# A change to a kernel

A Trainium2 kernel in raw Bass. Each change is traced through the code before it is run; then its result is given, and at the end why.

## The inputs

From the reference program:

~~~python
D_MODEL = 1024
BATCH = 1
SEQ = 256
DEPTH = 2
MEM_LEN = 256
MIX_WIDTH = D_MODEL
HG_WIDTH = MIX_WIDTH // 2
HG_HEADS = 4
HG_DK = HG_WIDTH // HG_HEADS
HG_DV = HG_WIDTH // HG_HEADS
HG_CHUNK = 64
ATT_WIDTH = MIX_WIDTH - HG_WIDTH
ATT_HEADS = 8
ATT_DH = ATT_WIDTH // ATT_HEADS
DILATED_PATTERNS = ((128, 1), (512, 4), (2048, 16))
ROPE_THETA = 10000.0
X_HEADS = 4
X_DH = D_MODEL // X_HEADS
N_GROUPS = 4
EXPERTS_PER_GROUP = 4
N_EXPERTS = N_GROUPS * EXPERTS_PER_GROUP
TOP_K_IN_GROUP = 2
EXPERT_FF = 512
NORM_EPS = 1e-6
IN_PROJ_WIDTH = 4 * HG_WIDTH + 3 * ATT_WIDTH
IN_SPLITS = (HG_WIDTH, 2 * HG_WIDTH, 3 * HG_WIDTH, 4 * HG_WIDTH,
             4 * HG_WIDTH + ATT_WIDTH, 4 * HG_WIDTH + 2 * ATT_WIDTH)
kernel_name = 'hybrid_hgrn2_dilated_attn_hmoe'
F32 = jnp.float32
_drawn_inputs = setup_inputs
def setup_inputs(seed: int = 0) -> dict:
    key = jax.random.key(seed)
    ks = jax.random.split(key, 24)
    def w(k, shape, fan_in):
        return jax.random.normal(k, shape, F32) * (fan_in ** -0.5)
    def gain(k, shape):
        return 1.0 + 0.02 * jax.random.normal(k, shape, F32)
    return {
        'x': jax.random.normal(ks[0], (BATCH, SEQ, D_MODEL), F32),
        'mem': jax.random.normal(ks[1], (BATCH, MEM_LEN, D_MODEL), F32),
        'positions': (jnp.arange(SEQ, dtype=jnp.int32)[None, :]
                      + jax.random.randint(ks[2], (BATCH, 1), 0, 4096, dtype=jnp.int32)),
        'norm_mix': gain(ks[3], (DEPTH, D_MODEL)),
        'w_in': w(ks[4], (DEPTH, D_MODEL, IN_PROJ_WIDTH), D_MODEL),
        'hg_lower_bounds': 1.0 + 0.1 * jax.random.normal(ks[5], (DEPTH, HG_WIDTH), F32),
        'hg_out_norm': gain(ks[6], (DEPTH, HG_WIDTH)),
        'w_out': w(ks[7], (DEPTH, MIX_WIDTH, D_MODEL), MIX_WIDTH),
        'norm_cross': gain(ks[8], (DEPTH, D_MODEL)),
        'norm_mem': gain(ks[9], (DEPTH, D_MODEL)),
        'wq_x': w(ks[10], (DEPTH, D_MODEL, D_MODEL), D_MODEL),
        'wkv_x': w(ks[11], (DEPTH, D_MODEL, 2 * D_MODEL), D_MODEL),
        'wo_x': w(ks[12], (DEPTH, D_MODEL, D_MODEL), D_MODEL),
        'norm_ffn': gain(ks[13], (DEPTH, D_MODEL)),
        'w_router_group': w(ks[14], (DEPTH, D_MODEL, N_GROUPS), D_MODEL),
        'w_router_expert': w(ks[15], (DEPTH, D_MODEL, N_EXPERTS), D_MODEL),
        'w_gate': w(ks[16], (DEPTH, N_EXPERTS, D_MODEL, EXPERT_FF), D_MODEL),
        'w_up': w(ks[17], (DEPTH, N_EXPERTS, D_MODEL, EXPERT_FF), D_MODEL),
        'w_down': w(ks[18], (DEPTH, N_EXPERTS, EXPERT_FF, D_MODEL), EXPERT_FF),
        'norm_final': gain(ks[19], (D_MODEL,)),
    }
def setup_inputs(seed=0):
    import zlib
    import numpy as np
    out = dict(_drawn_inputs(seed))
    spreads = {}
    factors = {'norm_cross': 4.041, 'norm_mem': 3.051, 'norm_final': 2.844}
    for name, (base, spread) in spreads.items():
        noise = np.random.default_rng([zlib.crc32(name.encode()), seed]).standard_normal(out[name].shape)
        drawn = base * np.exp(spread * noise) if base else spread * noise
        out[name] = __import__('jax').numpy.asarray(drawn.astype(out[name].dtype))
    for name, factor in factors.items():
        out[name] = (out[name] * factor).astype(out[name].dtype)
    return out
~~~

## The kernel

This version passes the check below. Parts that the changes do not touch are left out, as marked.

~~~python
from contextlib import ExitStack
import numpy as np
import concourse.bass as bass
from concourse import mybir
P = 128
ALU = mybir.AluOpType
ACT = mybir.ActivationFunctionType
F32 = mybir.dt.float32
I32 = mybir.dt.int32
AX = mybir.AxisListType.X
D = 1024
C = D // P
T = 256
M = T // P
DEPTH = 2
HG_HEADS = 4
ATT_HEADS = 8
DH = 64
X_HEADS = 4
X_DH = D // X_HEADS
N_GROUPS = 4
N_EXPERTS = 16
FF = 512
W = 512
NEG = -1.0e30
EPS = 1e-6
ROPE_THETA = 10000.0
SLOTS = 6
UNITS = ["hf", "hq", "hi", "aq", "ak", "av", "hg", "k0", "k1", "v0", "v1", "o0", "o1", "q0", "q1", "p0", "p1", "router"]
MIX_ROUNDS = len(UNITS) // SLOTS
PAIRS = N_EXPERTS // 2
ROUNDS = MIX_ROUNDS + PAIRS
# ... lines 33 to 56 left out
JOBS = job_list()
NAMES = [n for n, _ in JOBS]
NJ = len(JOBS)
EMPTIER = dict(JOBS)
NTH = {n: sum(w == EMPTIER[n] for _, w in JOBS[:i + 1]) for i, (n, _) in enumerate(JOBS)}
EMPTIED = {w: sum(x == w for _, x in JOBS) for w in "AD"}
LAST_USE = {"hf": "hf1", "hq": "hq1", "hi": "hi1", "aq": "aq1", "ak": "ak1", "av": "av1", "hg": "hg1",
            "k0": "kv1", "k1": "kv3", "v0": "kv5", "v1": "kv7", "o0": "wo01", "o1": "wo11",
            "q0": "qx1", "q1": "qx3", "p0": "ox01", "p1": "ox11", "router": "rt"}
SCORES = [(0, (0, 2, 4, 6)), (0, (1, 3, 5, 7)), (1, (0, 2)), (1, (1, 3)), (1, (4, 6)), (1, (5, 7))]
MOE_JOBS = 20
MOE_FREE = {0: 12, 1: 12, 2: 14, 3: 14, 4: 20, 5: 20}
DVE_LINKS = 136
DVE_PAIR_LINKS = 8 + 4
POOL_LINKS = 5
class Chain:
    def __init__(self, eng, sem):
        self.eng, self.sem, self.base, self.n = eng, sem, 0, 0
    def link(self, ins):
        self.n += 1
        ins.then_inc(self.sem, 1)
        self.eng.wait_ge(self.sem, self.base + self.n)
    def enter(self, base):
        self.base, self.n = base, 0
def trunk(nc, x_in, mem_in, pos_in, inv_in, gains_in, lb_in, og_in, w_in, w_out, wq, wkv, wo, w_router,
          w_gate, w_up, w_down, nf_in, out):
    ctx = ExitStack()
    with ctx:
        def sb(name, shape, dt=F32):
            return ctx.enter_context(nc.sbuf_tensor(name, shape, dt))
        def sem(name):
            return ctx.enter_context(nc.semaphore(name))
# ... lines 89 to 98 left out
        S = sb("S", [P, M, HG_HEADS, P])
        PT = sb("PT", [P, 3, ATT_HEADS, P])
        S01 = PT[:, 2, 0:HG_HEADS, :]
        KT = sb("KT", [P, 8, T])
# ... lines 103 to 107 left out
        ident = sb("ident", [P, P])
        gains = sb("gains", [P, DEPTH, 40])
        cur = sb("cur", [P, 40])
        og = sb("og", [P, W])
# ... lines 112 to 117 left out
        Q = work[:, 0, :].rearrange("p (a t) -> p a t", a=HG_HEADS)
        K = work[:, 1, :].rearrange("p (a t) -> p a t", a=HG_HEADS)
        F = work[:, 2, :].rearrange("p (a t) -> p a t", a=HG_HEADS)
        TOT = work[:, 3, :].rearrange("p (a t) -> p a t", a=HG_HEADS)
        E = work[:, :, :].rearrange("p a b -> p (a b)")
# ... lines 123 to 141 left out
        banks = [ctx.enter_context(nc.psum_tensor(f"bank{i}", [P, W], F32)) for i in range(8)]
# ... lines 143 to 176 left out
        moe_done = sem("moe_done")
        g_exp = sem("g_exp")
        act_done = sem("act_done")
        actT_done = sem("actT_done")
        added = sem("added")
        dve_chain, pool_chain, act_chain = sem("dve_chain"), sem("pool_chain"), sem("act_chain")
        fin_done, out_done = sem("fin_done"), sem("out_done")
        def bank(name):
            return banks[NAMES.index(name) % 8]
        def wait_job(eng, L, name):
            eng.wait_ge(job_done, L * NJ + NAMES.index(name) + 1)
        def wait_emptied(eng, L, name):
            who = EMPTIER[name]
            eng.wait_ge(empt[who], L * EMPTIED[who] + NTH[name])
        def unit_source(L, u):
            name = UNITS[u]
            starts = {"hq": 0, "hf": 512, "hi": 1024, "hg": 1536, "aq": 2048, "ak": 2560, "av": 3072}
            if name in starts:
                t, n0 = w_in, starts[name]
            elif name == "router":
                return w_router[bass.ds(L, 1), :, :].rearrange("l (p c) n -> p (l c) n", c=C), N_GROUPS + N_EXPERTS
            else:
                t, n0 = {"k0": (wkv, 0), "k1": (wkv, 512), "v0": (wkv, 1024), "v1": (wkv, 1536), "o0": (w_out, 0),
                         "o1": (w_out, 512), "q0": (wq, 0), "q1": (wq, 512), "p0": (wo, 0), "p1": (wo, 512)}[name]
            return t[bass.ds(L, 1), :, n0:n0 + W].rearrange("l (p c) n -> p (l c) n", c=C), W
        def unit(name, n=W):
            return ring[:, UNITS.index(name) % SLOTS, 0:C * n].rearrange("p (c n) -> p c n", c=C)
# ... lines 204 to 211 left out
        HALF_PI = float(np.pi / 2)
# ... lines 213 to 230 left out
        def _(sp):
            for L in range(DEPTH):
                for u, name in enumerate(UNITS):
                    s = u % SLOTS
                    if u < SLOTS:
                        sp.wait_ge(moe_done, MOE_JOBS * PAIRS * L + MOE_FREE[s])
                    else:
                        wait_job(sp, L, LAST_USE[UNITS[u - SLOTS]])
                    src, n = unit_source(L, u)
                    sp.dma_start(unit(name, n), src).then_inc(loaded[s], 16)
                with sp.Fori(0, PAIRS) as p:
                    for s in range(SLOTS):
                        e = sp.snap(2 * p + N_EXPERTS * L + s % 2)
                        wait_job(sp, L, LAST_USE[UNITS[(MIX_ROUNDS - 1) * SLOTS + s]])
                        sp.wait_ge(moe_done, (MOE_JOBS * PAIRS) * L + MOE_JOBS * p + MOE_FREE[s])
                        w = (w_gate, w_up, w_down)[s // 2]
                        sp.dma_start(ring[:, s, :], w[bass.ds(e, 1), :, :].rearrange("e p n -> p (e n)"))\
                          .then_inc(loaded[s], 16)
        @block.tensor
        def _(pe):
            def wait_unit(L, name):
                u = UNITS.index(name)
                pe.wait_ge(loaded[u % SLOTS], 16 * ROUNDS * L + 16 * (u // SLOTS + 1))
            def open_bank(L, name):
                i = NAMES.index(name)
                if i >= 8:
                    wait_emptied(pe, L, NAMES[i - 8])
                return banks[i % 8]
            def close(ins):
                ins.then_inc(job_done, 1)
            def transposes(L, name, src, rows=P):
                b = open_bank(L, name)
                for k, s in enumerate(src):
                    last = nc.tensor.transpose(b[:, k * P:(k + 1) * P], s, ident[:, :])
                close(last)
            def by_columns(src, m, c2):
                v = src[:, m, :].rearrange("p (k c) -> p c k", c=C)
                return [v[:, 4 * c2 + k, :] for k in range(4)]
            def project(L, name, lhs, m, w):
                b = open_bank(L, name)
                for c in range(C):
                    last = nc.tensor.matmul(b[:, :], lhs[:, c, m * P:(m + 1) * P], w[:, c, :], start=(c == 0), stop=(c == C - 1))
                close(last)
            def project_T(L, name, rhs, w, n2):
                b = open_bank(L, name)
                for k in range(2):
                    for c in range(C):
                        last = nc.tensor.matmul(b[:, k * T:(k + 1) * T], w[:, c, (n2 + k) * P:(n2 + k + 1) * P],
                                                rhs[:, c, :], start=(c == 0), stop=(c == C - 1))
                close(last)
# ... lines 281 to 291 left out
            for L in range(DEPTH):
# ... lines 293 to 386 left out
                    for m in range(M):
                        project(L, f"wo{n}{m}", hT, m, unit(f"o{n}"))
                for m in range(M):
                    pe.wait_ge(normed, 6 * L + 2 + m + 1)
                    for c2 in range(2):
                        transposes(L, f"t3_{m}{c2}", by_columns(xs, m, c2))
                wait_emptied(pe, L, "t3_11")
                for k in range(4):
                    wait_unit(L, f"q{k // 2}")
                    project_T(L, f"qx{k}", hT, unit(f"q{k // 2}"), 2 * (k % 2))
                wait_emptied(pe, L, "qx3")
                for m in range(M):
                    for g in range(2):
                        b = open_bank(L, f"sx{m}{g}")
                        for i in range(2):
                            h = 2 * g + i
                            for k in range(2):
                                last = nc.tensor.matmul(b[:, i * T:(i + 1) * T], QxT[:, 2 * h + k, m * P:(m + 1) * P],
                                                        KT[:, 2 * h + k, :], start=(k == 0), stop=(k == 1))
                        close(last)
                for m in range(M):
                    wait_emptied(pe, L, f"sx{m}1")
                    for jb in range(2):
                        transposes(L, f"pt{m}{jb}", [Px[:, m, h, jb * P:(jb + 1) * P] for h in range(X_HEADS)])
                for m in range(M):
                    wait_emptied(pe, L, f"pt{m}1")
                    for g in range(2):
                        b = open_bank(L, f"px{m}{g}")
                        for i in range(2):
                            h = 2 * g + i
                            for jb in range(2):
                                last = nc.tensor.matmul(b[:, i * T:(i + 1) * T], PTx[:, 2 * m + jb, h, :],
                                                        Vx[:, jb, h * T:(h + 1) * T], start=(jb == 0), stop=(jb == 1))
                        close(last)
                for m in range(M):
                    wait_emptied(pe, L, f"px{m}1")
                    for c2 in range(2):
                        transposes(L, f"t4_{m}{c2}", by_columns(xs, m, c2))
                wait_emptied(pe, L, "t4_11")
                for n in range(2):
                    wait_unit(L, f"p{n}")
                    for m in range(M):
                        project(L, f"ox{n}{m}", hT, m, unit(f"p{n}"))
                for m in range(M):
                    pe.wait_ge(normed, 6 * L + 4 + m + 1)
                    for c2 in range(2):
                        transposes(L, f"t5_{m}{c2}", by_columns(xs, m, c2))
                wait_emptied(pe, L, "t5_11")
                NR = N_GROUPS + N_EXPERTS
                wait_unit(L, "router")
                b = open_bank(L, "rt")
                for c in range(C):
                    last = nc.tensor.matmul(b[0:NR, 0:T], unit("router", NR)[:, c, :], hT[:, c, :], start=(c == 0), stop=(c == C - 1))
                close(last)
                wait_emptied(pe, L, "rt")
                b = open_bank(L, "rl")
                for m in range(M):
                    last = nc.tensor.transpose(b[:, m * NR:(m + 1) * NR], early[0:NR, m * P:(m + 1) * P], ident[0:NR, 0:NR])
                close(last)
                pe.wait_ge(gates_done, L + 1)
                def fill(p, s):
                    pe.wait_ge(loaded[s], 16 * ROUNDS * L + 16 * p + 16 * (MIX_ROUNDS + 1))
                def pair(p):
                    n4 = 4 * PAIRS * L + 4 * p
                    for b2 in range(2):
                        for s in (b2, 2 + b2):
                            fill(p, s)
                            w = ring[:, s, :].rearrange("p (c n) -> p c n", c=C)
                            for m in range(M):
                                if s < 2:
                                    pe.wait_ge(act_done, n4 + 2 * b2)
                                for c in range(C):
                                    last = nc.tensor.matmul(banks[(0 if s < 2 else 2) + m][:, :], hT[:, c, m * P:(m + 1) * P],
                                                            w[:, c, :], start=(c == 0), stop=(c == C - 1))
                                last.then_inc(moe_done, 1)
                        for m in range(M):
                            pe.wait_ge(act_done, n4 + 2 * b2 + m + 1)
                            pe.wait_ge(actT_done, n4 + 2 * b2 + m)
                            av = actb[:, m, :].rearrange("p (k c) -> p c k", c=4)
                            for k in range(4):
                                last = nc.tensor.transpose(banks[4][:, k * P:(k + 1) * P], av[:, k, :], ident[:, :])
                            last.then_inc(moe_done, 1)
                            pe.wait_ge(actT_done, n4 + 2 * b2 + m + 1)
                            if m == 0:
                                fill(p, 4 + b2)
                            w = ring[:, 4 + b2, :].rearrange("p (c n) -> p c n", c=4)
                            for n in range(2):
                                pe.wait_ge(added, 2 * n4 + 4 * b2 + 2 * m)
                                for c in range(4):
                                    last = nc.tensor.matmul(banks[5 + n][:, :], actT[:, c, :], w[:, c, n * W:(n + 1) * W],
                                                            start=(c == 0), stop=(c == 3))
                                last.then_inc(moe_done, 1)
                with pe.Fori(0, PAIRS) as p:
                    pair(p)
        @block.scalar
        def _(act):
            act.dma_start(x[:, :, :], x_in.rearrange("(m p) d -> p m d", p=P)).then_inc(x_loaded, 16)
            act.dma_start(E[:, 0:M * D].rearrange("p (m d) -> p m d", m=M), mem_in.rearrange("(m p) d -> p m d", p=P))\
               .then_inc(mem_loaded, 16)
            with nc.allow_non_contiguous_dma(reason="small vectors, once"):
                for l in range(DEPTH):
                    act.dma_start(gains[:, l, 0:32].rearrange("p (g c) -> p g c", g=4),
                                  gains_in[:, l, :].rearrange("g (p c) -> p g c", c=C)).then_inc(small_loaded, 16)
                    act.dma_start(gains[:, l, 32:36], lb_in[l, :].rearrange("(h p) -> p h", p=P)).then_inc(small_loaded, 16)
                act.dma_start(early[:, 0:M].bitcast(I32), pos_in.rearrange("(m p) -> p m", p=P)).then_inc(small_loaded, 16)
                act.dma_start(early[:, 64:96], inv_in.partition_broadcast(P)).then_inc(small_loaded, 16)
            act.wait_ge(mem_loaded, 16)
            act.wait_ge(zeroed, 1)
            for m in range(M):
                nc.scalar.activation(sq, E[:, m * D:(m + 1) * D], ACT.Square, accum_out=mss[:, m:m + 1]).then_inc(mem_sq, 1)
                act.wait_ge(mem_sq, m + 1)
            act.wait_ge(lb_max, 1)
            nc.scalar.activation(gains[:, :, 36:40], gains[:, :, 36:40], ACT.Exp).then_inc(lb_exp, 1)
            act.wait_ge(trig_arg, 1)
            nc.scalar.activation(cosT[:, :, :], cosT[:, :, :], ACT.Sin)
            nc.scalar.activation(sinT[:, :, :], sinT[:, :, :], ACT.Sin).then_inc(tables_done, 1)
            def squares(count):
                for m in range(M):
                    nc.scalar.activation(sq, x[:, m, :], ACT.Square, accum_out=ss[:, m:m + 1]).then_inc(sq_done, 1)
                    act.wait_ge(sq_done, count + m + 1)
            act.wait_ge(x_loaded, 16)
            for L in range(DEPTH):
                act.wait_ge(added, 8 * PAIRS * L)
                act.wait_ge(y_done, 4 * L)
                with nc.allow_non_contiguous_dma(reason="one row to all partitions"):
                    act.dma_start(og[:, :], og_in[bass.ds(L, 1), :].rearrange("l n -> (l n)").partition_broadcast(P)).then_inc(og_loaded, 16)
                squares(6 * L)
                def empty(name, dst, func=ACT.Copy, scale=1.0, view=None):
                    wait_job(act, L, name)
                    src = bank(name)[:, :] if view is None else view
                    nc.scalar.activation(dst, src, func, scale=scale).then_inc(empt["A"], 1)
                def halves(name):
                    return bank(name)[:, :].rearrange("p (a t) -> p a t", a=2)
                for k in range(2):
                    empty(f"hf{k}", F[:, 2 * k:2 * k + 2, :], ACT.Exp, -1.0, halves(f"hf{k}"))
                for k in range(2):
                    empty(f"hq{k}", Q[:, 2 * k:2 * k + 2, :], view=halves(f"hq{k}"))
                for m in range(M):
                    empty(f"hi{m}", hi[:, m, :])
                for m in range(M):
                    empty(f"av{m}", vaug[:, m, :, 0:DH], view=bank(f"av{m}")[:, :].rearrange("p (h d) -> p h d", d=DH))
                for m in range(M):
                    wait_job(act, L, f"hg{m}")
                    nc.scalar.activation(gg[:, m, :], bank(f"hg{m}")[:, :], ACT.Exp, scale=-1.0).then_inc(gate_exp, 1)
                for w, name in enumerate(("qT", "kT")):
                    for m in range(M):
                        empty(f"{name}{m}", attT[:, 4 * w:4 * w + 4, m * P:(m + 1) * P], scale=(DH ** -0.5 if w == 0 else 1.0),
                              view=bank(f"{name}{m}")[:, :].rearrange("p (g t) -> p g t", t=P))
                for j in range(8):
                    if j < 4:
                        empty(f"kv{j}", KT[:, 2 * j:2 * j + 2, :], view=halves(f"kv{j}"))
                    else:
                        empty(f"kv{j}", Vx[:, j % 2, ((j - 4) // 2) * W:((j - 4) // 2 + 1) * W])
                at = 0
                for k, (m, heads) in enumerate(SCORES):
                    act.wait_ge(max_done, 6 * L + k + 1)
                    n = (m + 1) * P
                    for h in heads:
                        e = E[:, m * D + h * n:m * D + (h + 1) * n]
                        last = nc.scalar.activation(e, e, ACT.Exp, bias=nmx[:, at:at + 1])
                        at += 1
                    last.then_inc(e_done, 1)
                for m in range(M):
                    wait_job(act, L, f"hp{m}")
                    nc.scalar.activation(rot[:, m * W:(m + 1) * W], bank(f"hp{m}")[:, :], ACT.Square).then_inc(hsq_done, 1)
                def rows_T(t):
                    for m in range(M):
                        for c2 in range(2):
                            empty(f"{t}_{m}{c2}", hT[:, 4 * c2:4 * c2 + 4, m * P:(m + 1) * P],
                                  view=bank(f"{t}_{m}{c2}")[:, :].rearrange("p (c t) -> p c t", c=4))
                wait_job(act, L, "kv7")
                rows_T("t2")
                wait_emptied(act, L, "wo11")
                squares(6 * L + 2)
                act.wait_ge(hms_done, 2 * L + 2)
                for k in range(4):
                    empty(f"qx{k}", QxT[:, 2 * k:2 * k + 2, :], view=halves(f"qx{k}"))
                for m in range(M):
                    for g in range(2):
                        act.wait_ge(xmax_done, 4 * L + 2 * m + g + 1)
                        for i in range(2):
                            h = 2 * g + i
                            last = nc.scalar.activation(Px[:, m, h, :], bank(f"sx{m}{g}")[:, i * T:(i + 1) * T], ACT.Exp,
                                                        bias=xmx[:, m, h:h + 1], scale=X_DH ** -0.5, accum_out=xden[:, m, h:h + 1])
                        last.then_inc(empt["A"], 1)
                rows_T("t4")
                wait_emptied(act, L, "ox11")
                squares(6 * L + 4)
                empty("rt", early[0:20, 0:T], view=bank("rt")[0:20, 0:T])
                act.wait_ge(lmax_done, 2 * L + 1)
                for m in range(M):
                    last = nc.scalar.activation(lexp[:, m, :], logits[:, m, 0:N_GROUPS], ACT.Exp, bias=ngmx[:, m:m + 1],
                                                accum_out=gsum[:, m:m + 1])
                last.then_inc(lexp_done, 1)
                act.wait_ge(lmax_done, 2 * L + 2)
                nc.scalar.activation(e2[:, :], e2[:, :], ACT.Exp).then_inc(lexp_done, 1)
                with act.Fori(0, PAIRS) as p:
                    n4 = 4 * PAIRS * L + 4 * p
                    moe = MOE_JOBS * PAIRS * L + MOE_JOBS * p + MOE_JOBS
                    for b2 in range(2):
                        for m in range(M):
                            act.wait_ge(moe_done, moe + 10 * b2 + m + 1)
                            act.wait_ge(act_done, n4 + 2 * b2)
                            nc.scalar.activation(gexp[:, m, :], banks[m][:, :], ACT.Exp, scale=-1.0).then_inc(g_exp, 1)
                        for m in range(M):
                            act.wait_ge(moe_done, moe + 10 * b2 + 4 + 3 * m + 1)
                            nc.scalar.activation(actT[:, :, :], banks[4][:, :].rearrange("p (c t) -> p c t", c=4), ACT.Copy)\
                              .then_inc(actT_done, 1)
            act.wait_ge(added, 8 * PAIRS * DEPTH)
            act.wait_ge(y_done, 4 * DEPTH)
            with nc.allow_non_contiguous_dma(reason="one row to all partitions"):
                act.dma_start(Vx[:, 0, :], nf_in.partition_broadcast(P)).then_inc(nf_loaded, 16)
            squares(6 * DEPTH)
            for m in range(M):
                act.wait_ge(fin_done, m + 1)
                act.dma_start(out[m * P:(m + 1) * P, :], xs[:, m, :]).then_inc(out_done, 16)
            act.wait_ge(out_done, 16 * M)
        @block.gpsimd
        def _(pool):
            chain = Chain(pool, pool_chain)
            link = chain.link
            nc.gpsimd.memset(sm[:, :], 0.0).then_inc(zeroed, 1)
            pool.wait_ge(zeroed, 1)
            nc.gpsimd.iota(PT[:, 0, 0, :].bitcast(I32), pattern=[[1, P]], base=P, channel_multiplier=-1)
            nc.gpsimd.iota(PT[:, 1, 0, :].bitcast(I32), pattern=[[1, P]], base=0, channel_multiplier=0)
            nc.gpsimd.iota(PT[:, 1, 1, :].bitcast(I32), pattern=[[0, P]], base=0, channel_multiplier=1).then_inc(iota_done, 1)
            nc.gpsimd.iota(io16, pattern=[[1, N_EXPERTS]], base=0, channel_multiplier=0, allow_small_or_imprecise_dtypes=True)\
              .then_inc(iota_done, 1)
            link(nc.gpsimd.memset(expo, -0.5))
            nc.gpsimd.memset(ident[:, :], 0.0).then_inc(ident_done, 1)
            pool.wait_ge(ident_done, 1)
            nc.gpsimd.affine_select(out=ident[:, :], in_=ident[:, :], compare_op=ALU.not_equal, fill=1.0, base=0,
                                    pattern=[[-1, P]], channel_multiplier=1).then_inc(ident_done, 1)
            nc.gpsimd.memset(S[:, :, :, :], 0.0)
            nc.gpsimd.memset(pad8[:, :, :], NEG)
            nc.gpsimd.memset(vaug[:, :, :, :], 1.0).then_inc(zeroed, 1)
            def root(dst, src, n, width):
                link(nc.gpsimd.tensor_scalar(dst, src, 1.0 / n, EPS, ALU.mult, ALU.add))
                return nc.gpsimd.tensor_tensor(dst, dst, expo[:, 0:width], ALU.pow)
            pool.wait_ge(mem_sq, 2)
            root(mrs, mss, D, 2).then_inc(mem_rstd, 1)
            first = chain.n
            for L in range(DEPTH):
                chain.enter(first + POOL_LINKS * L)
                pool.wait_ge(gains_done, 1)
                pool.wait_ge(gates_done, L)
                nc.gpsimd.tensor_copy(cur[:, :], gains[:, bass.ds(L, 1), :].rearrange("p l n -> p (l n)")).then_inc(cur_done, 1)
                def norm(k):
                    pool.wait_ge(sq_done, 6 * L + 2 * k + 2)
                    root(rstd, ss, D, 2).then_inc(rstd_done, 1)
                norm(0)
                tot_n = 0
                pool.wait_ge(f_done, 2 * L + 2)
                for prev, cu in zip([F] + tots, tots):
                    pv = prev.rearrange("p a (b u) -> p a b u", u=2)
                    nc.gpsimd.tensor_tensor(cu, pv[:, :, :, 0], pv[:, :, :, 1], ALU.mult).then_inc(tot_done, 1)
                    tot_n += 1
                    pool.wait_ge(tot_done, 6 * L + tot_n)
                wait_job(pool, L, "hg1")
                pool.wait_ge(mem_kept, 4)
                pool.wait_ge(cur_done, L + 1)
                nc.gpsimd.tensor_tensor(hT[:, :, :], memT[:, :, :], cur[:, 16:24].unsqueeze(2).to_broadcast([P, C, T]), ALU.mult)\
                  .then_inc(memg_done, 1)
                for j in range(7):
                    h = 1 << j
                    tj = [F] + tots
                    for m in range(M):
                        kv = K[:, :, m * P:(m + 1) * P].rearrange("p a (b u i) -> p a b u i", u=2, i=h)[:, :, :, 0, :]
                        tv = tj[j][:, :, m * (P // h):(m + 1) * (P // h)].rearrange("p a (b u) -> p a b u", u=2)[:, :, :, 1]
                        wait_job(pool, L, f"lev{j + 1}_{m}")
                        nc.gpsimd.tensor_tensor(kv, kv, tv.unsqueeze(3).to_broadcast([P, HG_HEADS, P // (2 * h), h]), ALU.mult)\
                          .then_inc(k_done, 1)
                        pool.wait_ge(k_done, 14 * L + 2 * j + m + 1)
                for m in range(M):
                    pool.wait_ge(hms_done, 2 * L + m + 1)
                    root(hrs[:, m, :], hss[:, m, :], P, HG_HEADS).then_inc(hrs_done, 1)
                norm(1)
                norm(2)
                assert chain.n == POOL_LINKS, f"POOL_LINKS = {chain.n}"
            pool.wait_ge(sq_done, 6 * DEPTH + 2)
            chain.enter(first + POOL_LINKS * DEPTH)
            root(rstd, ss, D, 2).then_inc(rstd_done, 1)
        @block.vector
        def _(dve):
            chain = Chain(dve, dve_chain)
            link = chain.link
            V = nc.vector
            dve.wait_ge(iota_done, 2)
            dve.wait_ge(zeroed, 2)
            dif, fi, pi = (PT[:, 0, 0, :].bitcast(I32), PT[:, 1, 0, :].bitcast(I32), PT[:, 1, 1, :].bitcast(I32))
            tmp = PT[:, 2, 0, :].bitcast(I32)
            ge, le, m4, m16 = (PT[:, 2, k, :] for k in range(1, 5))
            V.tensor_scalar(ge, dif, float(P), None, ALU.is_ge)
            V.tensor_scalar(le, dif, float(P), None, ALU.is_le)
            link(V.tensor_scalar(tmp, dif, 3, None, ALU.bitwise_and))
            link(V.tensor_scalar(m4, tmp, 0.0, None, ALU.is_equal))
            link(V.tensor_scalar(tmp, dif, 15, None, ALU.bitwise_and))
            link(V.tensor_scalar(m16, tmp, 0.0, None, ALU.is_equal))
            V.tensor_scalar(bias0[:, :], le, 1.0, -NEG, ALU.subtract, ALU.mult)
            link(V.tensor_tensor(bias10[:, :], ge, m4, ALU.max))
            link(V.tensor_scalar(bias10[:, :], bias10[:, :], 1.0, -NEG, ALU.subtract, ALU.mult))
            link(V.tensor_tensor(m4, m4, m16, ALU.add))
            link(V.tensor_tensor(cnt[:, 1, :], le, m4, ALU.add))
            link(V.tensor_scalar(m4, m4, 1.0, None, ALU.add))
            link(V.tensor_tensor(cnt[:, 0, :], ge, m4, ALU.mult))
            link(V.tensor_tensor(fi, fi, pi, ALU.bitwise_xor))
            V.tensor_scalar(lev[:, 0, :], dif, float(P), None, ALU.is_equal)
            for j in range(7):
                link(V.tensor_scalar(tmp, fi, j, None, ALU.logical_shift_right))
                link(V.tensor_scalar(lev[:, j + 1, :], tmp, 1.0, None, ALU.is_equal))
                link(V.tensor_tensor(lev[:, j + 1, :], lev[:, j + 1, :], ge, ALU.mult))
            dve.wait_ge(mem_rstd, 1)
            dve.wait_ge(mem_loaded, 16)
            for m in range(M):
                V.tensor_scalar(E[:, m * D:(m + 1) * D], E[:, m * D:(m + 1) * D], mrs[:, m:m + 1], None, ALU.mult).then_inc(mem_scaled, 1)
            dve.wait_ge(small_loaded, 96)
            lb = [gains[:, l, 32:36] for l in range(DEPTH)]
            ex = [gains[:, l, 36:40] for l in range(DEPTH)]
            mx, tot = early[:, 100:104], early[:, 104:108]
            link(V.tensor_tensor(mx, lb[0], lb[1], ALU.max))
            V.tensor_tensor(ex[0], lb[0], mx, ALU.subtract)
            V.tensor_tensor(ex[1], lb[1], mx, ALU.subtract).then_inc(lb_max, 1)
            link(V.tensor_copy(posf, early[:, 0:M].bitcast(I32)))
            for m in range(M):
                last = V.tensor_scalar(sinT[:, m, :], early[:, 64:96], posf[:, m:m + 1], None, ALU.mult)
            link(last)
            ang = sinT[:, :, :].rearrange("p m k -> p (m k)")
            red = cosT[:, :, :].rearrange("p m k -> p (m k)")
            turns = early[:, 128:192]
            MAGIC = 1.5 * 2.0 ** 23
            two_pi = 2.0 * np.pi
            c1 = 6.28125
            c2 = float(np.float32(np.round((two_pi - c1) * 2.0 ** 20) / 2.0 ** 20))
            c3 = float(two_pi - c1 - c2)
            for table, shift in ((red, 0.25), (ang, 0.0)):
                link(V.tensor_scalar(turns, ang, 1.0 / two_pi, shift, ALU.mult, ALU.add))
                link(V.tensor_scalar(turns, turns, MAGIC, None, ALU.add))
                link(V.tensor_scalar(turns, turns, MAGIC, None, ALU.subtract))
                link(V.scalar_tensor_tensor(table, turns, -c1, ang, ALU.mult, ALU.add))
                link(V.scalar_tensor_tensor(table, turns, -c2, table, ALU.mult, ALU.add))
                link(V.scalar_tensor_tensor(table, turns, -c3, table, ALU.mult, ALU.add))
                if shift:
                    link(V.tensor_scalar(table, table, HALF_PI, None, ALU.add))
                link(V.tensor_scalar(table, table, 3.1415925, -3.1415925, ALU.min, ALU.max))
            V.tensor_copy(sm[:, 106:107], sm[:, 107:108]).then_inc(trig_arg, 1)
            dve.wait_ge(lb_exp, 1)
            link(V.tensor_tensor(tot, ex[0], ex[1], ALU.add))
            link(V.reciprocal(tot, tot))
            V.tensor_tensor(ex[0], ex[0], tot, ALU.mult)
            link(V.tensor_tensor(ex[1], ex[1], tot, ALU.mult))
            link(V.tensor_tensor(lb[1], ex[0], ex[1], ALU.add))
            V.tensor_tensor(lb[0], ex[0], ex[0], ALU.subtract)
            link(V.tensor_tensor(lb[1], lb[1], ex[0], ALU.subtract))
            for l in range(DEPTH):
                last = V.tensor_scalar(ex[l], lb[l], -1.0, 1.0, ALU.mult, ALU.add)
            last.then_inc(gains_done, 1)
# ... lines 743 to 748 left out
            def scale_rows(L, k):
                dve.wait_ge(rstd_done, 3 * L + k + 1)
                for m in range(M):
                    V.tensor_scalar(xs[:, m, :], x[:, m, :], rstd[:, m:m + 1], None, ALU.mult).then_inc(normed, 1)
            first = chain.n
            for L in range(DEPTH):
                chain.enter(first + DVE_LINKS * L)
                def emptied(ins):
                    ins.then_inc(empt["D"], 1)
                def rows_T(t, g0):
                    for m in range(M):
                        for c2 in range(2):
                            wait_job(dve, L, f"{t}_{m}{c2}")
                            emptied(V.tensor_tensor(hT[:, 4 * c2:4 * c2 + 4, m * P:(m + 1) * P],
                                                    bank(f"{t}_{m}{c2}")[:, :].rearrange("p (c t) -> p c t", c=4),
                                                    cur[:, g0 + 4 * c2:g0 + 4 * c2 + 4].unsqueeze(2).to_broadcast([P, 4, P]), ALU.mult))
# ... lines 765 to 859 left out
                def add_rows(t):
                    for n in range(2):
                        for m in range(M):
                            wait_job(dve, L, f"{t}{n}{m}")
                            xv = x[:, m, n * W:(n + 1) * W]
                            emptied(V.tensor_tensor(xv, bank(f"{t}{n}{m}")[:, :], xv, ALU.add))
                    wait_emptied(dve, L, f"{t}11")
# ... lines 867 to 871 left out
                        wait_job(dve, L, f"sx{m}{g}")
                        mv = xmx[:, m, 2 * g:2 * g + 2]
                        link(V.tensor_reduce(mv, bank(f"sx{m}{g}")[:, :].rearrange("p (h s) -> p h s", s=T), AX, ALU.max, negate=True))
                        V.tensor_scalar(mv, mv, X_DH ** -0.5, None, ALU.mult).then_inc(xmax_done, 1)
                for m in range(M):
                    for jb in range(2):
                        wait_job(dve, L, f"pt{m}{jb}")
                        emptied(V.tensor_copy(PTx[:, 2 * m + jb, :, :], bank(f"pt{m}{jb}")[:, :].rearrange("p (h t) -> p h t", t=P)))
                wait_emptied(dve, L, "sx11")
                link(V.reciprocal(xrd[:, :, :], xden[:, :, :]))
                for m in range(M):
                    for g in range(2):
                        wait_job(dve, L, f"px{m}{g}")
                        y = xs[:, m, g * W:(g + 1) * W].rearrange("p (h d) -> p h d", d=T)
                        emptied(V.tensor_tensor(y, bank(f"px{m}{g}")[:, :].rearrange("p (h d) -> p h d", d=T),
                                                xrd[:, m, 2 * g:2 * g + 2].unsqueeze(2).to_broadcast([P, 2, T]), ALU.mult))
                add_rows("ox")
                scale_rows(L, 2)
                rows_T("t5", 24)
                wait_job(dve, L, "rl")
                emptied(V.tensor_copy(logits[:, :, :], bank("rl")[:, 0:40].rearrange("p (m n) -> p m n", m=M)))
                wait_emptied(dve, L, "rl")
                link(V.tensor_copy(pad8[:, :, 0:N_GROUPS], logits[:, :, 0:N_GROUPS]))
                for m in range(M):
                    last = V.max(top8[:, m, :], pad8[:, m, :])
                link(last)
                V.tensor_scalar(ngmx.unsqueeze(2), top8[:, :, 0:1], -1.0, None, ALU.mult).then_inc(lmax_done, 1)
                for m in range(M):
                    last = V.max_index(idx8[:, m, :].bitcast(mybir.dt.uint32), top8[:, m, :], pad8[:, m, :])
                link(last)
                link(V.tensor_copy(idxf[:, :, :], idx8[:, :, :].bitcast(mybir.dt.uint32)))
                for m in range(M):
                    last = V.tensor_scalar(oneg[:, m, :], io16[:, 0:N_GROUPS], idxf[:, m, 0:1], None, ALU.is_equal)
                link(last)
                link(V.tensor_scalar(oneg[:, :, :], oneg[:, :, :], 1.0, -NEG, ALU.subtract, ALU.mult))
                for m in range(M):
                    last = V.tensor_tensor(elog[:, m, :].rearrange("p (g e) -> p g e", e=4),
                                           logits[:, m, N_GROUPS:].rearrange("p (g e) -> p g e", e=4),
                                           oneg[:, m, :].unsqueeze(2).to_broadcast([P, N_GROUPS, 4]), ALU.add)
                link(last)
                for m in range(M):
                    last = V.max(top8[:, m, :], elog[:, m, :])
                link(last)
                dve.wait_ge(lexp_done, 2 * L + 1)
                V.tensor_tensor(e2.unsqueeze(2), top8[:, :, 1:2], top8[:, :, 0:1], ALU.subtract).then_inc(lmax_done, 1)
                for m in range(M):
                    last = V.max_index(idx8[:, m, :].bitcast(mybir.dt.uint32), top8[:, m, :], elog[:, m, :])
                link(last)
                link(V.tensor_copy(idxf[:, :, :], idx8[:, :, :].bitcast(mybir.dt.uint32)))
                dve.wait_ge(lexp_done, 2 * L + 2)
                link(V.tensor_scalar(sc2, e2, 1.0, None, ALU.add))
                link(V.tensor_tensor(sc2, sc2, gsum, ALU.mult))
                link(V.reciprocal(w1, sc2))
                link(V.tensor_tensor(w2, w1, e2, ALU.mult))
                for m in range(M):
                    V.tensor_scalar(gates[:, m, :], io16, idxf[:, m, 0:1], w1[:, m:m + 1], ALU.is_equal, ALU.mult)
                    last = V.tensor_scalar(one1[:, m, :], io16, idxf[:, m, 1:2], w2[:, m:m + 1], ALU.is_equal, ALU.mult)
                link(last)
                V.tensor_tensor(gates[:, :, :], gates[:, :, :], one1[:, :, :], ALU.add).then_inc(gates_done, 1)
                dve.wait_ge(gates_done, L + 1)
                mixed = chain.n
                with dve.Fori(0, PAIRS) as p:
                    chain.enter(first + mixed + DVE_LINKS * L + DVE_PAIR_LINKS * p)
                    n4 = 4 * PAIRS * L + 4 * p
                    moe = MOE_JOBS * PAIRS * L + MOE_JOBS * p + MOE_JOBS
                    for b2 in range(2):
                        for m in range(M):
                            dve.wait_ge(g_exp, n4 + 2 * b2 + m + 1)
                            g = gexp[:, m, :]
                            link(V.tensor_scalar(g, g, 1.0, None, ALU.add))
                            link(V.reciprocal(g, g))
                            link(V.tensor_tensor(g, banks[m][:, :], g, ALU.mult))
                            dve.wait_ge(moe_done, moe + 10 * b2 + 2 + m + 1)
                            V.tensor_tensor(actb[:, m, :], banks[2 + m][:, :], g, ALU.mult).then_inc(act_done, 1)
                        for m in range(M):
                            for n in range(2):
                                dve.wait_ge(moe_done, moe + 10 * b2 + 4 + 3 * m + 1 + n + 1)
                                xv = x[:, m, n * W:(n + 1) * W]
                                gate = gates[:, m, bass.ds(2 * p + b2, 1)]
                                V.scalar_tensor_tensor(xv, banks[5 + n][:, :], gate, xv, ALU.mult, ALU.add).then_inc(added, 1)
                    assert chain.n == DVE_PAIR_LINKS, f"DVE_PAIR_LINKS = {chain.n}"
                assert mixed + DVE_PAIR_LINKS * PAIRS == DVE_LINKS, f"DVE_LINKS = {mixed + DVE_PAIR_LINKS * PAIRS}"
            chain.enter(first + DVE_LINKS * DEPTH)
            dve.wait_ge(added, 8 * PAIRS * DEPTH)
            dve.wait_ge(rstd_done, 3 * DEPTH + 1)
            dve.wait_ge(nf_loaded, 16)
            for m in range(M):
                V.scalar_tensor_tensor(xs[:, m, :], x[:, m, :], rstd[:, m:m + 1], Vx[:, 0, :], ALU.mult, ALU.mult).then_inc(fin_done, 1)
_INS = ["x", "mem", "positions", "inv", "gains", "hg_lower_bounds", "hg_out_norm", "w_in", "w_out", "wq_x", "wkv_x", "wo_x",
        "w_router", "w_gate", "w_up", "w_down", "norm_final"]
def kernel(**inputs):
    import numpy as _np
    import concourse.bacc as _bacc
    from concourse import mybir as _mybir
    from concourse.bass_utils import run_bass_kernel_spmd as _run
    a = {k: _np.ascontiguousarray(v) for k, v in inputs.items()}
    a["x"], a["mem"], a["positions"] = a["x"].reshape(T, D), a["mem"].reshape(T, D), a["positions"].reshape(T)
    a["inv"] = _np.power(_np.float32(ROPE_THETA), -_np.arange(0, DH, 2, dtype=_np.float32) / _np.float32(DH)).astype(_np.float32)
    a["gains"] = _np.stack([a.pop("norm_mix"), a.pop("norm_cross"), a.pop("norm_mem"), a.pop("norm_ffn")])
    a["w_router"] = _np.concatenate([a.pop("w_router_group"), a.pop("w_router_expert")], axis=2)
    for name in ("w_gate", "w_up", "w_down"):
        a[name] = a[name].reshape(DEPTH * N_EXPERTS, P, D * FF // P)
    nc = _bacc.Bacc("TRN2", target_bir_lowering=False, num_devices=1)
    arrays = {f"in_{n}": a[n] for n in _INS}
    args = [nc.dram_tensor(f"in_{n}", a[n].shape, _mybir.dt.from_np(a[n].dtype), kind="ExternalInput").ap() for n in _INS]
    out = nc.dram_tensor("out", (T, D), F32, kind="ExternalOutput").ap()
    trunk(nc, *args, out)
    r = _run(nc, [arrays], core_ids=[0])
    return r.results[0]["out"].reshape(1, T, D)
~~~

## The check

Each version is built for the chip and then run in the instruction-level simulator with its race detector on. The run must end, and the outputs must be finite and agree with the reference within bounds. A version can fail by a data race, a semaphore race, a deadlock, NaN or inf, wrong values, a read of memory that it has not written, or a refusal by the build. The simulator fills memory that was never written with NaN and refuses most reads of bytes that still belong to an earlier tile.

## Change 1, to the kernel above

~~~diff
--- before.py
+++ after.py
@@ -447,7 +447,7 @@
                 def fill(p, s):
                     pe.wait_ge(loaded[s], 16 * ROUNDS * L + 16 * p + 16 * (MIX_ROUNDS + 1))
                 def pair(p):
-                    n4 = 4 * PAIRS * L + 4 * p
+                    n4 = 4 * PAIRS * L + 4 * p + 4
                     for b2 in range(2):
                         for s in (b2, 2 + b2):
                             fill(p, s)
@@ -480,6 +480,8 @@
                     pair(p)
         @block.scalar
         def _(act):
+            act.sem_inc(actT_done, 4)
+            act.sem_inc(g_exp, 4)
             act.dma_start(x[:, :, :], x_in.rearrange("(m p) d -> p m d", p=P)).then_inc(x_loaded, 16)
             act.dma_start(E[:, 0:M * D].rearrange("p (m d) -> p m d", m=M), mem_in.rearrange("(m p) d -> p m d", p=P))\
                .then_inc(mem_loaded, 16)
@@ -506,7 +508,7 @@
                     act.wait_ge(sq_done, count + m + 1)
             act.wait_ge(x_loaded, 16)
             for L in range(DEPTH):
-                act.wait_ge(added, 8 * PAIRS * L)
+                act.wait_ge(added, 8 * PAIRS * L + 8)
                 act.wait_ge(y_done, 4 * L)
                 with nc.allow_non_contiguous_dma(reason="one row to all partitions"):
                     act.dma_start(og[:, :], og_in[bass.ds(L, 1), :].rearrange("l n -> (l n)").partition_broadcast(P)).then_inc(og_loaded, 16)
@@ -581,7 +583,7 @@
                 act.wait_ge(lmax_done, 2 * L + 2)
                 nc.scalar.activation(e2[:, :], e2[:, :], ACT.Exp).then_inc(lexp_done, 1)
                 with act.Fori(0, PAIRS) as p:
-                    n4 = 4 * PAIRS * L + 4 * p
+                    n4 = 4 * PAIRS * L + 4 * p + 4
                     moe = MOE_JOBS * PAIRS * L + MOE_JOBS * p + MOE_JOBS
                     for b2 in range(2):
                         for m in range(M):
@@ -592,7 +594,7 @@
                             act.wait_ge(moe_done, moe + 10 * b2 + 4 + 3 * m + 1)
                             nc.scalar.activation(actT[:, :, :], banks[4][:, :].rearrange("p (c t) -> p c t", c=4), ACT.Copy)\
                               .then_inc(actT_done, 1)
-            act.wait_ge(added, 8 * PAIRS * DEPTH)
+            act.wait_ge(added, 8 * PAIRS * DEPTH + 8)
             act.wait_ge(y_done, 4 * DEPTH)
             with nc.allow_non_contiguous_dma(reason="one row to all partitions"):
                 act.dma_start(Vx[:, 0, :], nf_in.partition_broadcast(P)).then_inc(nf_loaded, 16)
@@ -671,6 +673,8 @@
             chain = Chain(dve, dve_chain)
             link = chain.link
             V = nc.vector
+            dve.sem_inc(act_done, 4)
+            dve.sem_inc(added, 8)
             dve.wait_ge(iota_done, 2)
             dve.wait_ge(zeroed, 2)
             dif, fi, pi = (PT[:, 0, 0, :].bitcast(I32), PT[:, 1, 0, :].bitcast(I32), PT[:, 1, 1, :].bitcast(I32))
@@ -932,7 +936,7 @@
                 mixed = chain.n
                 with dve.Fori(0, PAIRS) as p:
                     chain.enter(first + mixed + DVE_LINKS * L + DVE_PAIR_LINKS * p)
-                    n4 = 4 * PAIRS * L + 4 * p
+                    n4 = 4 * PAIRS * L + 4 * p + 4
                     moe = MOE_JOBS * PAIRS * L + MOE_JOBS * p + MOE_JOBS
                     for b2 in range(2):
                         for m in range(M):
@@ -952,7 +956,7 @@
                     assert chain.n == DVE_PAIR_LINKS, f"DVE_PAIR_LINKS = {chain.n}"
                 assert mixed + DVE_PAIR_LINKS * PAIRS == DVE_LINKS, f"DVE_LINKS = {mixed + DVE_PAIR_LINKS * PAIRS}"
             chain.enter(first + DVE_LINKS * DEPTH)
-            dve.wait_ge(added, 8 * PAIRS * DEPTH)
+            dve.wait_ge(added, 8 * PAIRS * DEPTH + 8)
             dve.wait_ge(rstd_done, 3 * DEPTH + 1)
             dve.wait_ge(nf_loaded, 16)
             for m in range(M):
~~~

### Trace

1. Hunks in order.
   - PE, `pair`: `n4` gains 4. It feeds the waits on `act_done`, `actT_done` and, doubled, `added`.
   - ACT prologue: `act.sem_inc(actT_done, 4)` and `act.sem_inc(g_exp, 4)` are new.
   - ACT layer head: the wait on `added` gains 8.
   - ACT expert loop: `n4` gains 4. It feeds the `act_done` wait.
   - ACT tail: the wait on `added` gains 8.
   - DVE prologue: `dve.sem_inc(act_done, 4)` and `dve.sem_inc(added, 8)` are new.
   - DVE expert loop: `n4` gains 4. It feeds the `g_exp` wait.
   - DVE tail: the wait on `added` gains 8.
   No buffer, bank, shape or address is altered.

2. PE waits, first trip (L=0, p=0, so n4=4).
   - For b2=0, `pe.wait_ge(act_done, n4 + 2 * b2)` asks for 4. The DVE prologue gives exactly 4.
   - Before the transposes, `n4 + 2 * b2 + m + 1` asks for 5 at m=0 and 6 at m=1. The increments from `V.tensor_tensor(actb[:, m, :], ...)` bring 4 to 5, then 6.
   - For b2=1 the s=1 matmuls ask for 6, which means both halves of b2=0 are consumed. The later waits ask for 7 and 8.
   - Middle trip L=0, p=3: n4=16. Three earlier pairs made 12 increments, and 12+4=16.
   - Last trip L=1, p=7: n4=32+28+4=64. Fifteen earlier pairs made 60, and 60+4=64. The final wait is 64+2+1+1=68, and the total is 64+4=68.
   Each `act_done` wait still names the same event as before.

3. `actT_done` on PE. At the first trip the wait before the bank 4 transposes asks for `n4 + 2 * b2 + m` = 4, the bias alone. That is right, since no earlier copy has to leave bank 4. After the transposes it asks for 5, which is the first ACT copy of bank 4 into `actT`. For m=1 it asks for 5, then 6. At b2=1 it asks for 6, 7, 7 and 8. The last wait of the kernel is 64+2+1+1=68, against 64 real copies plus 4. Could a transpose start before bank 4 is emptied? At m=1 the wait for 5 needs one real copy beyond the bias, so it cannot.

4. `added` on PE: `pe.wait_ge(added, 2 * n4 + 4 * b2 + 2 * m)`. Does doubling fit the bias of 8? 2*n4 = 8 at the start, equal to `dve.sem_inc(added, 8)`.
   - At b2=0, m=1 it asks for 10: the two additions of m=0 have read banks 5 and 6.
   - At b2=1, m=0 it asks for 12, after four additions.
   - p=3 gives 32, which is 24 real plus 8.
   - L=1, p=7, b2=1, m=1 gives 128+4+2=134, which is 126 real plus 8. The kernel ends at 128+8=136.
   Banks 5 and 6 are protected exactly as before. A bias of 4 would have stalled here, but the code adds 8.

5. ACT in the expert loop. `act.wait_ge(act_done, n4 + 2 * b2)` asks for 4 at first, the bias alone, then 6 at b2=1 and 8 at p=1, these two satisfied by the previous half's consumption of `gexp`. `act.wait_ge(moe_done, moe + ...)` is unchanged. Its `moe` already carries an extra `MOE_JOBS`, while PE's visible increments number 20 per pair. The instruction giving that initial 20 is not among the printed lines. The change touches neither that instruction nor any use of `moe_done`, so the 21 asked for at the first trip is the 21 of the passing version.

6. DVE in the expert loop. `dve.wait_ge(g_exp, n4 + 2 * b2 + m + 1)` asks for 5 at first. ACT's bias is 4, so one real Exp of bank 0 must finish before `V.tensor_scalar(g, g, 1.0, ...)` reads `gexp`. At m=1 it asks for 6, and at b2=1 for 7 and 8. The last is 68, against 64 real plus 4. A missing shift here would have let DVE read `gexp` too early. The shifted `n4` in the DVE hunk closes that.

7. ACT waits on `added` outside the loop.
   - L=0: `act.wait_ge(added, 8)`, met by the DVE prologue.
   - L=1: 64+8=72, which is all 64 additions of layer 0 plus 8. `squares(6)` therefore still reads finished `x`.
   - Tail: 128+8=136, the full total, before `Vx` is overwritten and `squares(12)` runs. The DVE tail also asks for 136.
   All three are exact.

8. Can a new nonzero wait close a cycle? Waits for 0 have become real waits at L=0. The two DVE increments stand before `dve.wait_ge(iota_done, 2)`, the first DVE wait shown, and the two ACT increments stand before its first DMA. None of the four depends on another engine. ACT at L=0 may block until DVE issues its first instructions, and DVE needs nothing from ACT to do that. PE's wait for `actT_done` 4 is likewise fed by the start of ACT. No cycle forms.

9. Are the bare increments safe as signals? The Trainium skill (PSUM — Partial Sum Buffer) warns that an increment on a sequencer-only instruction does not report completion of earlier engine work. These four precede all engine work printed for their blocks, and they stand for no data. Their counts are consumed as "nothing earlier to wait for". Every wait guarding data needs at least one further increment, attached to the producing `activation`, `tensor_tensor` or `scalar_tensor_tensor`. The warning therefore meets nothing here.

10. Can different increments meet one wait? Each of the four semaphores has a single incrementing engine in the printed code: `g_exp` and `actT_done` from ACT, `act_done` and `added` from DVE. The bias is issued first on the same stream.
   - Could the first real increment of `act_done` stand in for part of the bias at PE's wait for 4? It needs `moe_done` at 23, which PE raises only after passing that wait for s=0.
   - The first `added` increment needs the first down projection, which follows PE's wait for 8. It also follows ACT's wait for 8 at the L=0 head, since the projections depend on work ACT does after it.
   - The first real `g_exp` increment is separated from its bias by the whole mixer, and the first DVE wait asks for 5.
   Every threshold has one definite reaching increment.

11. Remaining users of the names. The printed SP and GpSimd code waits on none of the four. `gates_done`, `normed`, `job_done` and the `empt` counts are independent. `Chain` keeps its own semaphore, and the new `sem_inc` calls do not pass through `link`, so `chain.n`, `DVE_LINKS` and both asserts keep their values. Lines 765 to 859 and 293 to 386 are left out; a use of these semaphores there cannot be judged. The x read printed for layer 1 in `scale_rows` sits behind `rstd_done`, which follows `squares` and so ACT's wait for 72.

12. Build concerns. The thresholds stay linear in the loop variable with a larger constant: 4p+const and 8p+const. The peak value is 136, below the 340 that `moe_done` reaches. No semaphore or memory is allocated. `sem_inc` does not appear in the printed base code. The extra `MOE_JOBS` in `moe` implies that some initial increment of that kind already exists, which leaves only slight doubt about the call.

13. Weighing. The change is a uniform bias, with every printed wait on the four semaphores shifted by the amount its incrementer adds. The riskiest access is DVE's read of `gexp` at the first trip, closed by `dve.wait_ge(g_exp, n4 + 2 * b2 + m + 1)` at 5 against a bias of 4. Next comes reuse of banks 5 and 6, closed by `2 * n4` matching the 8. The forecast is that the version passes, with the residual risk in left-out lines and in the form of the bare increment.

Verdict before the run: it passes the check (chance of passing: 93 in 100).

### Result

The version passed the check.

## Why change 1 passed

A near version deadlocked:

~~~text
DeadlockException: Deadlock detected!
simulate(): machine quiescent with 15 timeline(s) still parked — deadlock:
  Core 0: PE waits for DVE, DVE waits for ACT, ACT waits for PE.
  The program has branches, so an instruction said to be still to come may never run.
  Core 0: PE is stuck at I-1146 (EventSemaphore, just before kernel.py:467): act_done (Sem151) is 
~~~

From that version to this one:

~~~diff
--- before.py
+++ after.py
@@ -482,4 +482,5 @@
         def _(act):
             act.sem_inc(actT_done, 4)
+            act.sem_inc(g_exp, 4)
             act.dma_start(x[:, :, :], x_in.rearrange("(m p) d -> p m d", p=P)).then_inc(x_loaded, 16)
             act.dma_start(E[:, 0:M * D].rearrange("p (m d) -> p m d", m=M), mem_in.rearrange("(m p) d -> p m d", p=P))\
~~~

The decisive rule comes from the code: where every wait on a counter is to name the same event as before, the counter's offset must equal the offset added to each wait on it. The easiest break is `g_exp`. DVE's wait is `dve.wait_ge(g_exp, n4 + 2 * b2 + m + 1)` with `n4` raised by 4, so its first threshold is 5. The line `act.sem_inc(g_exp, 4)` makes the first real Exp the fifth count. At the last trip the wait is 64+2+1+1 = 68, against 64 real increments plus 4.

The near version lacks only that line. By the code, ACT raises `g_exp` to 2 with its two Exps of b2=0, then waits for the first transposes through `moe_done`. DVE waits for `g_exp` 5 and never writes `actb`, so `act_done` stays at its offset of 4. PE has finished the gate and up matmuls and wants `act_done` 5 before the transposes. The message states this ring, "PE waits for DVE, DVE waits for ACT, ACT waits for PE", and names `act_done` as PE's semaphore. It does not print the semaphores of DVE and ACT; `g_exp` and `moe_done` are likely from the code.

The other three counters match too: 4 for `act_done` and `actT_done`, and 8 for `added`, where `2 * n4` doubles the 4.

On a chip. No chip run of this version is shown, and a pass in the simulator leaves that open.

The trace in hindsight. The forecast was right. Step 6 decided it, with the first DVE threshold of 5 against an offset of 4. Its remark that an unshifted wait would release DVE too early holds, but it is the opposite mistake to the near version's missing increment, and step 6 did not trace that one. Step 4's totals recount: 134 = 126+8 and 136 = 128+8. Step 10's 23 also holds: 20 plus two gate groups and one up group.

Step 5 left the initial 20 of `moe_done` to unprinted lines, and step 11 left open other uses of the four semaphores. Step 12 doubted the `sem_inc` call. The pass settles that the build accepts the call and that no unseen wait breaks this run.

To carry over. When a semaphore's starting count is shifted, list its initial increment and every wait on it, including doubled or derived thresholds, and check that first and last thresholds exceed the old ones by exactly that shift.
